# A change to a kernel

A Trainium2 kernel in raw Bass. Each change is traced through the code before it is run; then its result is given, and at the end why.

## The inputs

From the reference program:

~~~python
D_MODEL = 1024
BATCH = 1
SEQ = 512
DEPTH = 2
DEC_BATCH = 8
DEC_SEQ = 16
PAST_LEN = 512
CHUNK = 64
MIX_WIDTH = D_MODEL
RET_HEADS = 4
RET_HEAD_DIM = 64
RET_WIDTH = RET_HEADS * RET_HEAD_DIM
FOX_HEADS = 8
FOX_HEAD_DIM = 64
FOX_WIDTH = FOX_HEADS * FOX_HEAD_DIM
CONV_DIM = MIX_WIDTH - RET_WIDTH - FOX_WIDTH
CONV_W = 3
FFN_CONV_W = 3
D_FF = 256 * ((8 * D_MODEL // 3 + 255) // 256)
FOX_QBLOCK = 128
ROPE_BASE = 10000.0
NORM_EPS = 1e-6
PROJ_SIZES = (RET_WIDTH,) * 4 + (FOX_WIDTH,) * 3 + (FOX_HEADS,) + (CONV_DIM,) * 3
PROJ_DIM = sum(PROJ_SIZES)
kernel_name = "hybrid_streaming_retention_fox_conv"
_drawn_inputs = setup_inputs
def setup_inputs(seed: int = 0) -> dict:
    key = jax.random.key(seed)
    ks = jax.random.split(key, 24)
    f32 = jnp.float32
    nrm = lambda k, shape, sc: jax.random.normal(k, shape, f32) * sc
    return {
        "x_prompt": nrm(ks[0], (BATCH, SEQ, D_MODEL), 1.0),
        "x_sample": nrm(ks[1], (DEC_BATCH, DEC_SEQ, D_MODEL), 1.0),
        "cache_fox_k": nrm(ks[2], (DEPTH, DEC_BATCH, PAST_LEN, FOX_HEADS, FOX_HEAD_DIM), 1.0),
        "cache_fox_v": nrm(ks[3], (DEPTH, DEC_BATCH, PAST_LEN, FOX_HEADS, FOX_HEAD_DIM), 1.0),
        "cache_fox_logf": jax.nn.log_sigmoid(jax.random.uniform(ks[4], (DEPTH, DEC_BATCH, PAST_LEN, FOX_HEADS), f32, 1.0, 6.0)),
        "state_ret": nrm(ks[5], (DEPTH, DEC_BATCH, RET_HEADS, RET_HEAD_DIM, RET_HEAD_DIM), 0.3),
        "state_conv": nrm(ks[6], (DEPTH, DEC_BATCH, CONV_W - 1, CONV_DIM), 1.0),
        "state_ffn_conv": nrm(ks[7], (DEPTH, DEC_BATCH, FFN_CONV_W - 1, D_FF), 1.0),
        "norm_mix": 1.0 + nrm(ks[8], (DEPTH, D_MODEL), 0.02),
        "w_in": nrm(ks[9], (DEPTH, D_MODEL, PROJ_DIM), D_MODEL ** -0.5),
        "ret_gn_gain": 1.0 + nrm(ks[10], (DEPTH, RET_WIDTH), 0.02),
        "fox_q_gain": 1.0 + nrm(ks[11], (DEPTH, FOX_HEADS, FOX_HEAD_DIM), 0.02),
        "fox_k_gain": 1.0 + nrm(ks[12], (DEPTH, FOX_HEADS, FOX_HEAD_DIM), 0.02),
        "fox_f_bias": jax.random.uniform(ks[13], (DEPTH, FOX_HEADS), f32, 1.0, 6.0),
        "conv_w": nrm(ks[14], (DEPTH, CONV_W, CONV_DIM), CONV_W ** -0.5),
        "w_out": nrm(ks[15], (DEPTH, MIX_WIDTH, D_MODEL), MIX_WIDTH ** -0.5),
        "norm_ffn": 1.0 + nrm(ks[16], (DEPTH, D_MODEL), 0.02),
        "w_gate": nrm(ks[17], (DEPTH, D_MODEL, D_FF), D_MODEL ** -0.5),
        "w_up": nrm(ks[18], (DEPTH, D_MODEL, D_FF), D_MODEL ** -0.5),
        "ffn_conv_w": nrm(ks[19], (DEPTH, FFN_CONV_W, D_FF), FFN_CONV_W ** -0.5),
        "w_down": nrm(ks[20], (DEPTH, D_FF, D_MODEL), D_FF ** -0.5),
    }
def setup_inputs(seed=0):
    import zlib
    import numpy as np
    out = dict(_drawn_inputs(seed))
    spreads = {}
    factors = {'ret_gn_gain': 6.532, 'fox_q_gain': 8.0, 'fox_k_gain': 2.873}
    for name, (base, spread) in spreads.items():
        noise = np.random.default_rng([zlib.crc32(name.encode()), seed]).standard_normal(out[name].shape)
        drawn = base * np.exp(spread * noise) if base else spread * noise
        out[name] = __import__('jax').numpy.asarray(drawn.astype(out[name].dtype))
    for name, factor in factors.items():
        out[name] = (out[name] * factor).astype(out[name].dtype)
    return out
~~~

## The kernel

This version passes the check below. Parts that the changes do not touch are left out, as marked.

~~~python
from contextlib import ExitStack
import numpy as np
import concourse.bass as bass
from concourse import mybir
F32 = mybir.dt.float32
F32R = mybir.dt.float32r
BF16 = mybir.dt.bfloat16
ACT = mybir.ActivationFunctionType
ALU = mybir.AluOpType
X = mybir.AxisListType.X
P = 128
D = 1024
KT = D // P
SEQ, NB, NS, PAST = 512, 8, 16, 512
NTOK = SEQ + NB * NS
TT = NTOK // P
TP = SEQ // P
TS = TP
DEPTH = 2
RH, HD, FH = 4, 64, 8
RW, FW, CW = RH * HD, FH * HD, 256
# ... lines 22 to 36 left out
C0 = 2
# ... lines 38 to 62 left out
    par = p // HD
# ... lines 64 to 85 left out
class Banks:
    def __init__(self, full, free):
        self.full, self.free = full, free
        self.n = [0] * 8
        self.jobs = {}
        self.per = None
    def job(self, key, bank):
        assert key not in self.jobs
        self.jobs[key] = (bank, self.n[bank], self.per)
# ... lines 95 to 97 left out
        for _, bank in jobs:
            per[bank] += 1
        self.per = per
        for key, bank in jobs:
# ... lines 102 to 106 left out
        bank, before, per = self.jobs[key]
        v = l * self.n[bank] + (before + 1)
        return v if per is None else v + it * per[bank]
    def bank(self, key):
        return self.jobs[key][0]
    def wait_room(self, eng, key, l, it=None):
        eng.wait_ge(self.free[self.bank(key)], self.count(key, l, it))
    def wait_full_before(self, eng, key, l, it=None):
        eng.wait_ge(self.full[self.bank(key)], self.count(key, l, it) - 1)
    def wait_full(self, eng, key, l, it=None):
        eng.wait_ge(self.full[self.bank(key)], self.count(key, l, it))
    def wait_taken(self, eng, key, l, it=None):
        eng.wait_ge(self.free[self.bank(key)], self.count(key, l, it) + 1)
    def wait_all_taken(self, eng, keys, l):
        last = {self.bank(key): key for key in sorted(keys, key=lambda key: self.jobs[key][1])}
        for key in last.values():
            self.wait_taken(eng, key, l)
def chunk_banks():
    return {0: (3, 4, 5, 6, 7), 1: (1, 0, 2, 3, 4), 2: (5, 6, 7, 2, 1), 3: (3, 4, 0, 5, 6), 4: (7, 1, 2, 3, 4)}
# ... lines 126 to 132 stand in the diff
def fox_units():
    return [(hp, qbs) for hp in range(FH // 2) for qbs in FOX_PARTS]
def fox_offsets(qbs):
    o = 0
    for qb in qbs:
        yield qb, o, P * (qb + 1)
        o += P * (qb + 1)
def fox_stat(n, i, par):
    hp, j = divmod(n, 3)
    return 8 * hp + 2 * ((0, 1, 3)[j] + i) + par
def fox_banks_t(qbs):
    return 1 if qbs == (1,) else 2
# ... lines 145 to 155 stand in the diff
        jobs.append((("po", n), 7))
    return jobs
def down_jobs():
    return [(("d", "loop", nc, t), D_BANKS[5 * nc + t]) for nc in range(2) for t in range(TT)]
def end_jobs():
    return [(("d", "end", nc, t), 3 + (2 * t + nc) % 5) for t in range(TT) for nc in range(2)]
def plan_banks(banks):
# ... lines 163 to 171 left out
        for t in range(TT):
            j((name, t), TURN_BANKS[name][t])
    chunk(0)
    j("taps", 1)
    j(("fl", 0), 0)
    j(("fl", 1), 2)
# ... lines 178 to 189 stand in the diff
    j("rds1", 0)
    j("rso", 2)
    j("rsoT", 0)
    chunk(2)
    chunk(3)
    turns("qT")
    chunk(4)
    turns("kT")
# ... lines 198 to 200 left out
    for n, k in enumerate(("cc_", "ch_", "cb_")):
        for i in range(4):
            j((k, i // 2, i % 2), ((7, 1, 2, 3), (4, 6, 5, 0))[n % 2][i])
    for n, (hp, qbs) in enumerate(fox_units()):
        for par in range(2):
# ... lines 206 to 208 left out
    for n, (hp, qbs) in enumerate(fox_units()):
# ... lines 210 to 214 left out
        for key, b in batch_jobs(n):
# ... lines 216 to 229 left out
    for key, b in end_jobs():
# ... lines 231 to 233 left out
def build(nc, a):
    with ExitStack() as ctx:
# ... lines 236 to 239 left out
        bank = [ctx.enter_context(nc.psum_tensor(f"bank{i}", [P, 512], F32)) for i in range(8)]
        B = Banks([sem(f"full{i}") for i in range(8)], [sem(f"free{i}") for i in range(8)])
# ... lines 242 to 253 left out
        def region(*groups):
            start, ends, out = top[0], [], []
            for g in groups:
                o = start
                for name, shape, dt in g:
                    t, o = at(name, shape, dt, o)
                    out.append(t)
                ends.append(o)
            top[0] = max(ends)
            return out
# ... lines 264 to 283 left out
        pst = own("pst", [P, 2, HD])
# ... lines 285 to 289 left out
        (fqg, fkg, gng, qbd) = region(
            [("fqg", [P, FW], F32), ("fkg", [P, FW], F32), ("gng", [P, RW], F32)],
            [("qbd", [P, 2, P], F32)])
        (gains, os_, ncc) = region(
            [("gains", [P, D], F32)],
            [("os", [P, 4, P], F32), ("ncc", [P, PAST], F32R)])
        eb = own("eb", [P, 2, P], F32R)
        (fqT, fkT, fv, guhi, gulo, gact) = region(
# ... lines 298 to 322 stand in the diff
            [("ps", [P, 2, 640], F32), ("pTs", [P, 2, 640], F32), ("ob", [P, 2, P], F32)])
        oc = ccs
        kcache = (kb, kbo)
        SS, VAR, RS = 0, 8, 16
        FSS, FVAR, FRS = (32, 176), (80, 224), (128, 272)
        GS, GM, GQ, GV, GR = 320, 340, 360, 380, 400
        NM, RSUM, REC = 420, 452, 484
        SB = 516
        def col(c, n=1, rows_=P):
            return small[0:rows_, c:c + n]
# ... lines 333 to 370 left out
        vm_ready = sem("vm_ready")
# ... lines 372 to 456 left out
        def _(sp):
# ... lines 458 to 496 left out
            def first_loads(l, layer):
                sp.dma_start(gains[:, :], a["norm_mix"][bass.ds(layer, 1)].to_broadcast([P, D])).then_inc(gains_in, 16)
# ... lines 499 to 504 left out
            for l in range(DEPTH):
                def one(name):
                    return a[name][bass.ds(l, 1)]
                sp.dma_start(fbias[:, :], one("fox_f_bias").to_broadcast([P, FH])).then_inc(foxg_in, 16)
                sp.dma_start(rows[0:16, 0:CW], one("state_conv").rearrange("o b w c -> (o b w) c")).then_inc(rows_in, 16)
                sp.dma_start(rows[0:16, CW:], one("state_ffn_conv").rearrange("o b w c -> (o b w) c")).then_inc(rows_in, 16)
                sp.dma_start(rows[16:19, 0:CW], one("conv_w").rearrange("o w c -> (o w) c")).then_inc(rows_in, 16)
                sp.dma_start(rows[16:19, CW:], one("ffn_conv_w").rearrange("o w c -> (o w) c")).then_inc(rows_in, 16)
# ... lines 513 to 618 left out
        def _(pool):
            for b in range(8):
                pool.sem_inc(B.free[b], 1)
# ... lines 622 to 628 left out
            def rsqrt(ss, var, rs, n, scale, done):
                pool.tensor_scalar(col(var, n), col(ss, n), scale, EPS, ALU.mult, ALU.add)
                pool.drain()
                pool.tensor_tensor(col(rs, n), col(var, n), mhalf[:, 0:n], ALU.pow).then_inc(done, 1)
# ... lines 633 to 637 left out
            for l in range(DEPTH):
# ... lines 639 to 643 left out
                for t in range(TT):
# ... lines 645 to 647 left out
                    pool.tensor_tensor(kw[:, t, :].rearrange("p (h d) -> p h d", h=RH),
                                       n2[:, t % 2, 256:512].rearrange("p (h d) -> p h d", h=RH),
                                       K("kdec").rearrange("p (t h) -> p t h", t=TT)[:, t, :].unsqueeze(2).to_broadcast([P, RH, HD]),
                                       ALU.mult).then_inc(kw_ready, 1)
# ... lines 652 to 701 left out
                for b in range(NB):
                    if b >= 2:
                        B.wait_full(pool, ("sn", b - 2), l)
# ... lines 705 to 734 left out
        def _(act):
# ... lines 736 to 739 left out
            def upto(n, l):
                while split_to[0] <= n:
                    if split_to[0] >= SLOTS or l == 0:
                        wait_used(act, split_to[0] - SLOTS, l)
                    elif split_to[0] == 0:
                        B.wait_full(act, ("u", "loop", 1, 1), l - 1, PAIRS - 2)
                    else:
                        B.wait_full(act, ("d", "end", split_to[0] - 1, TT - 1), l - 1)
                    split(split_to[0], l)
                    split_to[0] += 1
# ... lines 750 to 752 left out
            def norm(which, l, splits):
                for t in range(TT + 1):
                    if t < TT:
# ... lines 756 to 759 left out
                        act.activation(xn[:, t % 2, :], x[:, t, :], ACT.Square, accum_out=col(SS + t)).then_inc(sumsq, 1)
# ... lines 761 to 773 left out
            for l in range(DEPTH):
                split_to[0] = 0
                def evac(key, out, l, it=None, view=None):
                    B.wait_full(act, key, l, it)
                    src = bank[B.bank(key)][:, :] if view is None else view(bank[B.bank(key)])
                    act.activation(out, src, ACT.Copy).then_inc(B.free[B.bank(key)], 1)
# ... lines 780 to 782 left out
                upto(FL + 1, l)
                evac("taps", taps[:, :, :], l, view=lambda b: b[:, 0:NCT * NTAP].rearrange("p (c n) -> p c n", c=NCT))
                upto(C0 + 4, l)
                for half in range(2):
                    evac(("fl", half), flr[:, half * HALF:(half + 1) * HALF], l, view=lambda b: b[0:FH, 0:HALF])
                upto(C0 + 6, l)
                def turned(name, dst, n, l):
                    for t in range(TT):
                        evac((name, t), dst[:, :, t * P:(t + 1) * P], l, view=quad)
                        if t in (1, 3):
                            upto(n + t - 1, l)
                turned("rt", rT, C0 + 7, l)
                for t in range(TT):
                    B.wait_full(act, ("c", 1, t), l)
# ... lines 797 to 803 stand in the diff
                act.wait_ge(gn_d, l + 1)
                act.activation(gnsq[:, :, :], gnd[:, :, :], ACT.Square).then_inc(gn_sq, 1)
                for c in (2, 3):
                    k_ = C0 + 4 * c + 3
                    upto(k_ + 2, l)
                    for t in range(TT):
# ... lines 810 to 813 left out
                        act.activation(tA[:, t % 2, :], bank[B.bank(("c", c, t))][:, :], ACT.Square).then_inc(fsq, 1)
                        if t == 1:
                            upto(k_ + 3, l)
                    turned(*(("qT", fqT) if c == 2 else ("kT", fkT)), k_ + 4, l)
                    if c == 2:
                        act.wait_ge(fl_z, l * 2 + 1)
                        act.activation(n1[:, 80:120], n1[:, 40:80], ACT.Exp, scale=-1.0).then_inc(fl_e, 1)
                        act.wait_ge(fl_z, l * 2 + 2)
                        act.activation(n1[:, 160:200], n1[:, 120:160], ACT.Ln).then_inc(fl_e, 1)
# ... lines 823 to 828 left out
                for key, dst, r_, r0 in (("cs", ncp, 8, 32), ("cc", ncc, 64, 64)):
# ... lines 830 to 832 left out
                    act.activation(nct[r0:r0 + r_, :], bk[r0:r0 + r_, :], ACT.Copy, scale=-1.0).then_inc(nct_ready, 1)
# ... lines 834 to 842 left out
                units = fox_units()
                NU = len(units)
                for n in range(NU + 3):
                    if n < NU:
                        hp, qbs = units[n]
# ... lines 848 to 856 left out
                        for par in range(2):
# ... lines 858 to 862 left out
                            ins.then_inc(B.free[B.bank(key)], 1)
                    if 2 <= n < NU + 2:
                        m = n - 2
                        hp, qbs = units[m]
# ... lines 867 to 871 left out
                    if n >= 3 and n % 3 == 2:
                        key = ("fo", n // 3 - 1)
                        B.wait_full(act, key, l)
                        act.activation(hhi[:, 1 + n // 3, 0:SEQ], bank[B.bank(key)][:, :], ACT.Copy).then_inc(cat_hi, 1)
# ... lines 876 to 881 left out
                def step(n):
# ... lines 883 to 887 left out
                    if n < NB:
                        act.wait_ge(smax, l * NB + n + 1)
                        o = SB + 8 * (n % 2)
                        for key, c0, n_, acc in ((("ss", n), 0, 512, 3), (("sn", n), 512, P, 4)):
                            act.activation(ps[:, n % 2, c0:c0 + n_], bank[B.bank(key)][:, 0:n_], ACT.Exp, bias=col(o + 2),
                                           accum_out=col(o + acc)).then_inc(B.free[B.bank(key)], 1)
# ... lines 894 to 896 left out
                act.activation(hhi[:, 2:6, SEQ:], os_[:, :, :], ACT.Copy).then_inc(cat_hi, 1)
                upto(G0 - 1, l)
                norm(1, l, {0: G0, 2: G0 + 1, 3: G0 + 2})
                def gate(tag, it=None):
                    for i in range(4):
# ... lines 902 to 911 left out
                        ins.then_inc(B.free[B.bank(key)], 1)
# ... lines 913 to 920 left out
                with act.Fori(0, PAIRS - 1) as it:
                    split_loop(2, l, it)
                    B.wait_room(act, ("d", "loop", 0, 1), l, it)
                    act.activation(guhi[:, :, :], gu[:, :, :], ACT.Copy).then_inc(gu_hi, 1)
# ... lines 925 to 934 left out
                act.activation(guhi[:, :, :], gu[:, :, :], ACT.Copy).then_inc(gu_hi, 1)
                for g in range(6):
                    B.wait_full(act, ("last", g), l)
                    act.activation(lrows[:, g * 512:(g + 1) * 512], bank[B.bank(("last", g))][0:NLAST, :],
                                   ACT.Copy).then_inc(B.free[B.bank(("last", g))], 1)
        @block.vector
        def _(dve):
            split_to = [0]
            def split(n, l, it=None):
                dve.wait_ge(hi_split, nth(n, l, it))
                s_, w_ = slot(n), width(n)
                dve.tensor_tensor(wlo[:, s_, 0:w_], raw[:, s_, 0:w_], whi[:, s_, 0:w_].bitcast(F32),
                                  ALU.subtract).then_inc(lo_split, 1)
            def upto(n, l):
                while split_to[0] <= n:
                    split(split_to[0], l)
                    split_to[0] += 1
            def lo(out, full_, hi):
                return dve.tensor_tensor(out, full_, hi.bitcast(F32), ALU.subtract)
            def norm(which, l, splits, before=lambda t: None):
                for t in range(TT + 1):
                    before(t)
                    if t < TT:
# ... lines 958 to 960 left out
                        dve.scalar_tensor_tensor(out=xn[:, t % 2, :], in0=x[:, t, :], scalar=col(RS + t), in1=gains[:, :],
                                                 op0=ALU.mult, op1=ALU.mult).then_inc(xn_ready, 1)
                    if t > 0:
                        for g in range(2):
                            key = ("hT", which, t - 1, g)
                            dve.wait_ge(h_hi, l * (4 * TT) + which * (2 * TT) + 2 * (t - 1) + g + 1)
                            lo(hlo[:, 4 * g:4 * g + 4, (t - 1) * P:t * P],
                               bank[B.bank(key)][:, :].rearrange("p (k n) -> p k n", k=4),
                               hhi[:, 4 * g:4 * g + 4, (t - 1) * P:t * P]).then_inc(B.free[B.bank(key)], 1)
# ... lines 970 to 973 left out
            def add_last(t, l):
                for c in range(2):
                    key = ("d", "end", c, t)
                    B.wait_full(dve, key, l)
                    dve.tensor_tensor(x[:, t, 512 * c:512 * c + 512], x[:, t, 512 * c:512 * c + 512],
                                      bank[B.bank(key)][:, :], ALU.add).then_inc(B.free[B.bank(key)], 1)
# ... lines 980 to 985 left out
            dve.tensor_copy(sel[:, :, :], small[:, 536:544].unsqueeze(2).to_broadcast([P, FH, P])).then_inc(sel_ready, 1)
            for l in range(DEPTH):
# ... lines 988 to 998 left out
                for t in range(TT):
# ... lines 1000 to 1011 left out
                    dve.tensor_tensor(tb[:, :, 1, :], xh[:, :, 0, :], sin.to_broadcast([P, 8, 32]),
                                      ALU.mult).then_inc(B.free[B.bank(key)], 1)
# ... lines 1014 to 1018 left out
                    nv = n2[:, t % 2, :].rearrange("p (h s d) -> p h s d", h=8, s=2)
                    dve.tensor_tensor(nv[:, :, 0, :], tav[:, :, 0, :], tb[:, :, 0, :], ALU.subtract)
                    dve.tensor_tensor(nv[:, :, 1, :], tav[:, :, 1, :], tb[:, :, 1, :], ALU.add).then_inc(rot_ready, 1)
                    if t in (0, 3):
                        upto(C0 + 6 + t // 3, l)
                upto(C0 + 10, l)
                dve.wait_ge(dec_in, l * 32 + 32)
                dve.wait_ge(kw_ready, l * TT + TT)
                B.wait_full(dve, "flT", l)
# ... lines 1028 to 1045 stand in the diff
                for h in range(RH):
                    if h == 2:
                        dve.wait_ge(vm_used, l * 2 + 1)
                    if h == 3:
                        B.wait_full(dve, "rds0", l)
                    dve.tensor_tensor(vm[:, h % 2, :].rearrange("p (b e) -> p b e", b=NB),
                                      rv[:, TS, h * HD:(h + 1) * HD].unsqueeze(1).to_broadcast([P, NB, HD]),
                                      K("bmask")[:, 0:NB].unsqueeze(2).to_broadcast([P, NB, HD]),
                                      ALU.mult).then_inc(vm_ready, 1)
                B.wait_full(dve, "rso", l)
                for hp in range(2):
                    key = f"rds{hp}"
                    dve.scalar_tensor_tensor(out=s0[:, hp, :], in0=s0[:, hp, :], scalar=K("g16")[:, hp:hp + 1],
# ... lines 1059 to 1077 stand in the diff
                dve.tensor_reduce(col(GV, 20), gnsq[:, :, :], X, ALU.add).then_inc(gn_v, 1)
                upto(C0 + 12, l)
                dve.wait_ge(gn_r, l + 1)
                dve.tensor_tensor(gnsq[:, :, :], gnd[:, :, :], col(GR, 20).unsqueeze(2).to_broadcast([P, 20, HD]), ALU.mult)
                dve.drain()
                dve.wait_ge(gs_ready, l + 1)
                dve.tensor_tensor(gs[:, :, :].rearrange("p t c -> p (t c)"), gnsq[:, :, :].rearrange("p g d -> p (g d)"),
                                  gs[:, :, :].rearrange("p t c -> p (t c)"), ALU.mult).then_inc(oret, 1)
                for c in (2, 3):
                    i = c - 2
                    k_ = C0 + 4 * c + 3
                    upto(k_ + 2, l)
                    gain = fqg if c == 2 else fkg
                    for t in range(TT + 1):
                        if t < TT:
                            dve.wait_ge(fsq, l * (2 * TT) + i * TT + t + 1)
                            dve.tensor_reduce(col(FSS[i] + 8 * t, 8), heads(tA[:, t % 2, :]), X, ALU.add).then_inc(fss, 1)
                        if t > 0:
# ... lines 1096 to 1099 left out
                            dve.tensor_tensor(heads(n1[:, :]), heads(bank[B.bank(key)][:, :]),
                                              col(FRS[i] + 8 * s_, 8).unsqueeze(2).to_broadcast([P, FH, HD]),
                                              ALU.mult).then_inc(B.free[B.bank(key)], 1)
                            dve.drain()
                            if s_ >= 2:
                                B.wait_full(dve, ("qT" if c == 2 else "kT", s_ - 2), l)
# ... lines 1106 to 1112 left out
                            dve.tensor_tensor(n2[:, s_ % 2, :], n1[:, :], gain[:, :], ALU.mult).then_inc(fn_ready, 1)
# ... lines 1114 to 1116 left out
                    if c == 2:
                        _, az, e, u_, lnu, d_, r_, q_, w_, o_ = (n1[:, 40 * i:40 * i + 40] for i in range(10))
                        z = lf[:, :, :].rearrange("p t h -> p (t h)")
                        dve.drain()
                        dve.scalar_tensor_tensor(out=az, in0=z, scalar=-1.0, in1=z, op0=ALU.mult, op1=ALU.max).then_inc(fl_z, 1)
                        dve.wait_ge(fl_e, l * 2 + 1)
                        dve.tensor_scalar(u_, e, 1.0, None, ALU.add).then_inc(fl_z, 1)
# ... lines 1124 to 1143 left out
                        dve.tensor_tensor(lexp[:, :].rearrange("p (b h) -> p b h", h=FH),
                                          lf[:, TS, :].unsqueeze(1).to_broadcast([P, 16, FH]),
                                          K("bmask").unsqueeze(2).to_broadcast([P, 16, FH]), ALU.mult).then_inc(lexp_ready, 1)
                upto(C0 + 19 + 3, l)
                dve.wait_ge(nct_ready, l * 3 + 1)
                dve.scalar_tensor_tensor(out=ncp[32:40, :], in0=bank[B.bank("cs")][32:40, :], scalar=-1.0,
                                         in1=nct[32:40, :].bitcast(F32), op0=ALU.mult,
                                         op1=ALU.subtract).then_inc(B.free[B.bank("cs")], 1)
                dve.wait_ge(nct_ready, l * 3 + 2)
                dve.tensor_copy(ctot[:, :], bank[B.bank("cc")][:, PAST - 1:PAST])
                dve.scalar_tensor_tensor(out=ncc[64:128, :], in0=bank[B.bank("cc")][64:128, :], scalar=-1.0,
                                         in1=nct[64:128, :].bitcast(F32), op0=ALU.mult,
                                         op1=ALU.subtract).then_inc(B.free[B.bank("cc")], 1)
                dve.drain()
                B.wait_full(dve, "cn", l)
                dve.tensor_scalar(wcn[:, :], bank[B.bank("cn")][:, 0:P], ctot[:, 0:1], -1.0, ALU.add,
                                  ALU.mult).then_inc(B.free[B.bank("cn")], 1)
# ... lines 1161 to 1166 left out
                def mul_bank(out_of, key, other):
                    ft, half = key[-2:]
                    for c0, c1, t0 in token_pieces(half):
                        src = bank[B.bank(key)][:, c0:c1]
                        t1 = None if t0 is None else t0 + c1 - c0
                        ins = dve.tensor_tensor(out_of(ft, t0, t1), by_batch(src) if t0 is None else src, other(ft, t0, t1),
# ... lines 1173 to 1182 left out
                def conv(out, u, ft, tap):
                    ins = dve.tensor_scalar(out[:, ft, 0:NY], u[:, ft, 0:NY], tap(0), None, ALU.mult)
                    for j in (1, 2):
                        dve.drain()
                        ins = dve.scalar_tensor_tensor(out=out[:, ft, :], in0=u[:, ft, j:j + NY], scalar=tap(j),
# ... lines 1188 to 1192 left out
                for i in range(4):
# ... lines 1194 to 1196 left out
                    mul_bank(in_padded(upad), key, plain(ccs)).then_inc(B.free[B.bank(key)], 1)
# ... lines 1198 to 1203 left out
                for i in range(4):
                    key = ("cb_", i // 2, i % 2)
                    B.wait_full(dve, key, l)
                    mul_bank(plain(oc), key, conv_out(ycv)).then_inc(B.free[B.bank(key)], 1)
                units = fox_units()
                NU = len(units)
                for n in range(NU + 4):
                    if n < NU:
                        hp, qbs = units[n]
# ... lines 1213 to 1223 left out
                    if 1 <= n < NU + 1:
                        m = n - 1
                        hp, qbs = units[m]
# ... lines 1227 to 1236 left out
                    if n >= 4 and n % 3 == 0:
                        hp = n // 3 - 2
                        key = ("fo", hp)
                        dve.wait_ge(cat_hi, l * HIS + 2 + hp)
                        lo(hlo[:, 2 + hp, 0:SEQ], bank[B.bank(key)][:, :],
                           hhi[:, 2 + hp, 0:SEQ]).then_inc(B.free[B.bank(key)], 1)
                for g in range(3):
# ... lines 1244 to 1246 left out
                    lo(hlo[:, 0:2, 256 * g:256 * g + w_], bank[B.bank(key)][:, :].rearrange("p (r c) -> p r c", r=2)[:, :, 0:w_],
                       hhi[:, 0:2, 256 * g:256 * g + w_]).then_inc(B.free[B.bank(key)], 1)
                def step(n):
                    if n < NB:
                        for p_ in (1, 3):
                            key = ("kt", n, p_)
                            B.wait_full(dve, key, l)
                            dve.tensor_copy(kT[:, p_, :], bank[B.bank(key)][:, :]).then_inc(B.free[B.bank(key)], 1)
                    if n >= 1:
# ... lines 1256 to 1265 left out
                        ins.then_inc(B.free[B.bank(key)], 1)
# ... lines 1267 to 1289 left out
                lo(hlo[:, 2:6, SEQ:], os_[:, :, :], hhi[:, 2:6, SEQ:]).then_inc(cat_lo, 1)
                def add(key, c, t, it=None):
                    B.wait_full(dve, key, l, it)
                    dve.tensor_tensor(x[:, t, 512 * c:512 * c + 512], x[:, t, 512 * c:512 * c + 512],
                                      bank[B.bank(key)][:, :], ALU.add).then_inc(B.free[B.bank(key)], 1)
# ... lines 1295 to 1306 left out
                def gate_conv(tag, ft, it=None):
# ... lines 1308 to 1312 left out
                    conv(gact, gpad, ft, lambda j: ftap[:, ft, j:j + 1]).then_inc(gconv, 1)
                def product(wait, done):
                    dve.drain()
                    dve.wait_ge(gsilu, done)
                    for i in range(4):
                        wait(i)
                        mul_bank(plain(gu), ("u", "pro", i // 2, i % 2), conv_out(gact)).then_inc(B.free[U_BANKS[i]], 1)
# ... lines 1320 to 1323 left out
                with dve.Fori(0, PAIRS - 1) as it:
# ... lines 1325 to 1328 left out
                    lo(gulo[:, :, :], gu[:, :, :], guhi[:, :, :]).then_inc(gu_ready, 1)
# ... lines 1330 to 1343 left out
                lo(gulo[:, :, :], gu[:, :, :], guhi[:, :, :]).then_inc(gu_ready, 1)
# ... lines 1345 to 1348 left out
        def _(pe):
            ident = K("ident")
            identb = maskb[:, 0:P]
            def mm(out, lhsT, rhs, start, stop):
                return pe.matmul(out, lhsT=lhsT, rhs=rhs, start=start, stop=stop, skip_group_check=True)
# ... lines 1354 to 1357 left out
            def fill(ins, key):
                ins.then_inc(B.full[B.bank(key)], 1)
# ... lines 1360 to 1398 left out
            def transposes(key, parts, l, it=None):
                B.wait_room(pe, key, l, it)
                if parts[0][1].shape[0] < P:
                    apart(pe)
                for dst, src in parts:
                    ins = pe.transpose(dst, src, ident[0:src.shape[0], 0:src.shape[0]])
                fill(ins, key)
# ... lines 1406 to 1433 left out
            for l in range(DEPTH):
# ... lines 1435 to 1448 left out
                for i in range(2):
                    ready(FL + i, l)
                    s_ = slot(FL + i)
                    for half in range(2):
# ... lines 1453 to 1460 left out
                        if i == 1:
                            fill(ins, key)
# ... lines 1463 to 1467 left out
                transposes("flT", [(bank[B.bank("flT")][:, t * FH:(t + 1) * FH], flr[:, t * P:(t + 1) * P])
                                   for t in range(TT)], l)
                B.wait_all_taken(pe, [("rt", t) for t in range(TT)] + [("c", 1, t) for t in range(TT)], l)
                units = ret_units()
                pieces = iter([(i, t) for i in range(3) for t in range(3)])
                def chunk2(i, tiles, l):
                    tm_slab(C0 + 8 + i, i, i == 3, (hhi, hlo), 2, 2 * i, [("c", 2, t) for t in range(TT)], l, tiles=tiles)
                def piece(l):
# ... lines 1476 to 1527 stand in the diff
                        ins.then_inc(vm_used, 1)
                    else:
                        fill(ins, key)
                piece(l)
                pe.wait_ge(qw_ready, l + 1)
                pe.wait_ge(s0_in, l * 64 + 64)
# ... lines 1534 to 1547 stand in the diff
                transposes("rsoT", [(bank[B.bank("rsoT")][:, hp * P:(hp + 1) * P], rso[:, hp * P:(hp + 1) * P])
                                    for hp in range(2)], l)
                chunk2(0, [TS], l)
                for i in (1, 2):
                    chunk2(i, [3, TS], l)
                chunk2(3, range(TT), l)
                chunk(3, l, "qT", lambda t: pe.wait_ge(fn_ready, l * (2 * TT) + t + 1))
                chunk(4, l, "kT", lambda t: pe.wait_ge(fn_ready, l * (2 * TT) + TT + t + 1))
                pe.wait_ge(lf_ready, l + 1)
                B.wait_room(pe, "cs", l)
                for i in range(TP):
                    ins = mm(bank[B.bank("cs")][0:40, P * i:], lfx[:, i, :], K("tri")[:, 384:896 - P * i], i == 0, i == TP - 1)
                fill(ins, "cs")
# ... lines 1561 to 1573 left out
                B.wait_all_taken(pe, [(name, t) for name in ("qT", "kT") for t in range(TT)]
                                 + [("c", 4, t) for t in range(TT)], l)
                units = fox_units()
                NU = len(units)
                for n in range(NU + 3):
                    if n < NU:
                        hp, qbs = units[n]
# ... lines 1581 to 1602 left out
                    if n >= 3:
                        m = n - 3
                        hp, qbs = units[m]
# ... lines 1606 to 1624 left out
                def step(n):
# ... lines 1626 to 1633 left out
                    if 1 <= n <= NB:
                        B.wait_taken(pe, ("ss", n - 1), l)
                        B.wait_taken(pe, ("sn", n - 1), l)
# ... lines 1637 to 1647 left out
                    if n < NB:
                        pe.wait_ge(q_ready, l * NB + n + 1)
                        for p_ in (2, 3):
                            B.wait_taken(pe, ("kt", n, p_), l)
# ... lines 1652 to 1754 left out
~~~

## The check

Each version is built for the chip and then run in the instruction-level simulator with its race detector on. The run must end, and the outputs must be finite and agree with the reference within bounds. A version can fail by a data race, a semaphore race, a deadlock, NaN or inf, wrong values, a read of memory that it has not written, or a refusal by the build. The simulator fills memory that was never written with NaN and refuses most reads of bytes that still belong to an earlier tile. The race detector takes semaphore waits and drains, with what follows from them, as order. Queue order serves between TensorE's matmuls and transposes, except in the row-tile case below; on another engine it does not order a compute instruction's write after an earlier compute instruction's read, whatever the distance. It also counts as data races, when nothing orders them, two engines on one PSUM bank and 32-partition quadrant, reads included; two matmuls from different row tiles of one tiling mode into one bank and quadrant; and two Pool instructions in which different Q7 cores both read or both write the same 16 partitions, the cores being counted from each operand's start partition. A wait on an engine's compute instruction covers its earlier compute instructions. Most reads of SBUF or PSUM bytes last written under another tensor's name are refused, padding included.

## Change 1, to the kernel above

~~~diff
--- before.py
+++ after.py
@@ -126,7 +126,9 @@
 TURNS = {0: (0, 1), 1: (2, 3), 2: (4,)}
 TURN_BANKS = {"rt": (5, 6, 7, 5, 6), "qT": (7, 2, 1, 7, 2), "kT": (0, 5, 6, 0, 5)}
 def ret_units():
-    return [(h, jb) for h in range(RH) for jb in range(TP)]
+    return [(hp, jb) for hp in range(RH // 2) for jb in range(TP)]
+RET_S = ((0, 1), (2, 3))
+RT_END = 4 * NTOK + 2 * TT * RW
 FOX_PARTS = ((1,), (2, 0), (3,))
 FOX_S = ((4, 5), (6, 0))
 FOX_T = (7, 3)
@@ -145,11 +147,12 @@
 D_BANKS = (4, 5, 6, 7, 4, 5, 6, 7, 4, 5)
 U_BANKS = (6, 7, 4, 5)
 STEPS = NB + 2
+K_BANKS = (0, 1, 3)
 def batch_jobs(n):
     jobs = []
     if n < NB:
-        jobs += [(("kt", n, p), p % 2) for p in range(4)]
-        jobs += [(("ss", n), 2 + n % 2), (("sn", n), 4)]
+        jobs += [(("kt", n, p), K_BANKS[(4 * n + p) % 3]) for p in range(4)]
+        jobs += [(("ss", n), 2), (("sn", n), 4)]
     if 1 <= n <= NB:
         jobs += [(("pt", n - 1), 6), (("so", n - 1), 5)]
     if n >= 1:
@@ -178,12 +181,14 @@
     chunk(1)
     turns("rt")
     j("flT", 7)
-    for n, u in enumerate(ret_units()):
-        j(("rs", u), n % 2)
-        if n == 0:
-            j(("ro", 0), 3)
-            j(("ro", 1), 4)
+    for n, (hp, jb) in enumerate(ret_units()):
+        for par in range(2):
+            j(("rs", n, par), RET_S[n % 2][par])
+        if jb == 0:
+            j(("rop", hp), 4)
     j("rst", 0)
+    for hp in range(2):
+        j(("ro", hp), 3 + hp)
     j("rss0", 1)
     j("rss1", 0)
     j("rds0", 1)
@@ -298,25 +303,27 @@
             [("fqT", [P, 4, NTOK], F32), ("fkT", [P, 4, NTOK], F32), ("fv", [P, TT, FW], F32)],
             [("guhi", [P, 2, NTOK], F32R), ("gulo", [P, 2, NTOK], F32R), ("gact", [P, 2, NY], F32)])
         gs = own("gs", [P, TT, RW])
-        (rT, kw, rv, decp, decs, s0, kb, kT, vb, _, pTf, rows, gpad, gu, _, lrows) = region(
+        (rT, kw, rv, decp, decs, s0, kb, kT, vb, _, pTf, _, vm, rows, gpad, gu, _, lrows) = region(
             [("rT", [P, 4, NTOK], F32), ("kw", [P, TT, RW], F32), ("rv", [P, TT, RW], F32),
              ("decp", [P, RH, SEQ], F32), ("decs", [P, RH, P], F32), ("s0", [P, 2, NB * HD], F32)],
             [("kb", [P, 4, FW], F32), ("kT", [P, 4, PAST], F32), ("vb", [P, 2, 4, FW], F32)],
             [("below", [P, 4, FW], F32), ("pTf", [P, 2, 2, 512], F32)],
+            [("to_decp", [P, RT_END], F32), ("vm", [P, 2, 512], F32)],
             [("rows", [NTAP, CW + DFF], F32)],
             [("gpad", [P, 2, PADDED], F32), ("gu", [P, 2, NTOK], F32), ("gap", [P, 512], F32),
              ("lrows", [NLAST, CW + DFF], F32)])
-        (upad, ccs, kbo, flr, gnd, gnsq, lc, lcd, lexp, nct) = region(
+        (upad, ccs, kbo, flr, gnd, gnsq, _, roT, lc, lcd, lexp, nct) = region(
             [("upad", [P, 2, PADDED], F32), ("ccs", [P, 2, NTOK], F32)],
             [("kbo", [P, 4, FW], F32)],
             [("flr", [FH, NTOK], F32)],
             [("gnd", [P, TT * RH, HD], F32), ("gnsq", [P, TT * RH, HD], F32)],
+            [("to_gnsq", [P, TT * RH * HD], F32), ("roT", [P, 2, SEQ], F32)],
             [("lc", [P, 4, 64], F32), ("lcd", [P, 4, 2, 64], F32), ("lexp", [P, P], F32),
              ("nct", [P, 512], F32R)])
-        (xn, tA, n2, n1, ptr, vm, rso, qw, ycv, pf, ps, pTs, ob) = region(
+        (xn, tA, n2, n1, ptr, rso, qw, ycv, pf, ps, pTs, ob) = region(
             [("xn", [P, 2, D], F32)],
             [("tA", [P, 2, 512], F32), ("n2", [P, 2, 512], F32), ("n1", [P, 512], F32)],
-            [("ptr", [P, 3, 512], F32), ("vm", [P, 2, 512], F32), ("rso", [P, 2 * P], F32),
+            [("ptr", [P, 2, 2, 512], F32), ("rso", [P, 2 * P], F32),
              ("qw", [P, 2, P], F32)],
             [("ycv", [P, 2, NY], F32)],
             [("pf", [P, 3, 2, 512], F32)],
@@ -797,7 +804,10 @@
                     bk = bank[B.bank(("c", 1, t))]
                     act.activation(gs[:, t, :], bk[:, 256:512], ACT.Silu).then_inc(silu_ready, 1)
                     act.activation(rv[:, t, :], bk[:, 0:256], ACT.Copy).then_inc(B.free[B.bank(("c", 1, t))], 1)
+                upto(C0 + 9, l)
+                evac(("rop", 0), roT[:, 0, :], l)
                 upto(C0 + 10, l)
+                evac(("rop", 1), roT[:, 1, :], l)
                 evac("rst", pst[:, :, :], l, view=lambda b: b[:, 0:2 * HD].rearrange("p (c n) -> p c n", c=2))
                 evac("rso", rso[:, :], l, view=lambda b: b[:, 0:2 * P])
                 upto(C0 + 11, l)
@@ -1028,18 +1038,19 @@
                 dve.wait_ge(foxg_in, l * 64 + 64)
                 dve.tensor_tensor(lf[:, :, :], bank[B.bank("flT")][:, 0:40].rearrange("p (t h) -> p t h", t=TT),
                                   fbias[:, :].unsqueeze(1).to_broadcast([P, TT, FH]), ALU.add).then_inc(B.free[B.bank("flT")], 1)
-                for n, (h, jb) in enumerate(ret_units()):
+                for n, (hp, jb) in enumerate(ret_units()):
                     N = SEQ - P * jb
-                    key = ("rs", (h, jb))
-                    B.wait_full(dve, key, l)
-                    dve.tensor_tensor(ptr[:, n % 3, 0:N], bank[B.bank(key)][:, 0:N], decp[:, h, 0:N],
-                                      ALU.mult).then_inc(B.free[B.bank(key)], 1)
+                    for par in range(2):
+                        key = ("rs", n, par)
+                        B.wait_full(dve, key, l)
+                        dve.tensor_tensor(ptr[:, n % 2, par, 0:N], bank[B.bank(key)][:, 0:N], decp[:, 2 * hp + par, 0:N],
+                                          ALU.mult).then_inc(B.free[B.bank(key)], 1)
                 dve.tensor_tensor(qw[:, :, :], rT[:, 0:2, SEQ:], K("qdec").rearrange("p (c n) -> p c n", c=2),
                                   ALU.mult).then_inc(qw_ready, 1)
                 for par in range(2):
                     key = f"rss{par}"
                     B.wait_full(dve, key, l)
-                    dve.tensor_tensor(ptr[:, 1, :].rearrange("p (c r n) -> p c r n", c=2, r=2)[:, :, par, :],
+                    dve.tensor_tensor(ptr[:, 0, 0, :].rearrange("p (c r n) -> p c r n", c=2, r=2)[:, :, par, :],
                                       bank[B.bank(key)][:, 0:2 * P].rearrange("p (c n) -> p c n", c=2),
                                       decs[:, :, :].rearrange("p (c r) n -> p c r n", r=2)[:, :, par, :],
                                       ALU.mult).then_inc(B.free[B.bank(key)], 1)
@@ -1059,19 +1070,27 @@
                                              in1=bank[B.bank(key)][:, :], op0=ALU.mult,
                                              op1=ALU.add).then_inc(B.free[B.bank(key)], 1)
                 dve.drain().then_inc(s_new, 1)
-                srcs = ((("ro", 0), 0, 8), (("ro", 1), 8, 8), ("rsoT", 16, 4))
-                def group(key, n):
-                    return bank[B.bank(key)][:, 0:n * HD].rearrange("p (g d) -> p g d", g=n)
-                for key, g0, n in srcs:
+                def by_pair(ap, hp):
+                    return ap.rearrange("p (t h r) -> p t h r", t=TP, h=2)[:, :, hp, :]
+                for hp in range(2):
+                    key = ("ro", hp)
                     B.wait_full(dve, key, l)
-                    dve.tensor_reduce(col(GS + g0, n), group(key, n), X, ALU.add)
+                    dve.tensor_reduce(by_pair(col(GS, 16), hp),
+                                      bank[B.bank(key)][:, :].rearrange("p (t r d) -> p t r d", t=TP, r=2), X, ALU.add)
+                B.wait_full(dve, "rsoT", l)
+                dve.tensor_reduce(col(GS + 16, 4), bank[B.bank("rsoT")][:, 0:4 * HD].rearrange("p (g d) -> p g d", g=4), X, ALU.add)
                 dve.drain()
                 dve.tensor_scalar(col(GM, 20), col(GS, 20), 1.0 / HD, None, ALU.mult)
                 dve.drain()
-                for key, g0, n in srcs:
-                    dve.tensor_tensor(gnd[:, g0:g0 + n, :], group(key, n),
-                                      col(GM + g0, n).unsqueeze(2).to_broadcast([P, n, HD]),
+                for hp in range(2):
+                    key = ("ro", hp)
+                    dve.tensor_tensor(gnd[:, 0:16, :].rearrange("p (t h r) d -> p t h r d", t=TP, h=2)[:, :, hp],
+                                      bank[B.bank(key)][:, :].rearrange("p (t r d) -> p t r d", t=TP, r=2),
+                                      by_pair(col(GM, 16), hp).unsqueeze(3).to_broadcast([P, TP, 2, HD]),
                                       ALU.subtract).then_inc(B.free[B.bank(key)], 1)
+                dve.tensor_tensor(gnd[:, 16:20, :], bank[B.bank("rsoT")][:, 0:4 * HD].rearrange("p (g d) -> p g d", g=4),
+                                  col(GM + 16, 4).unsqueeze(2).to_broadcast([P, 4, HD]),
+                                  ALU.subtract).then_inc(B.free[B.bank("rsoT")], 1)
                 dve.drain().then_inc(gn_d, 1)
                 upto(C0 + 11, l)
                 dve.wait_ge(gn_sq, l + 1)
@@ -1476,52 +1495,61 @@
                     i, t = next(pieces)
                     chunk2(i, [t], l)
                 for n in range(len(units) + 1):
-                    if n % 2 == 0 and 0 < n <= 12:
+                    if 1 <= n <= 6:
                         piece(l)
                     if n < len(units):
-                        h, jb = units[n]
-                        r0 = 64 * (h % 2)
-                        key = ("rs", (h, jb))
-                        B.wait_room(pe, key, l)
-                        fill(mm(bank[B.bank(key)][:, 0:SEQ - P * jb], rT[r0:r0 + 64, 2 + h // 2, jb * P:jb * P + P],
-                                rT[r0:r0 + 64, h // 2, jb * P:SEQ], True, True), key)
+                        hp, jb = units[n]
+                        for par in range(2):
+                            r0 = 64 * par
+                            key = ("rs", n, par)
+                            B.wait_room(pe, key, l)
+                            fill(mm(bank[B.bank(key)][:, 0:SEQ - P * jb], rT[r0:r0 + 64, 2 + hp, jb * P:jb * P + P],
+                                    rT[r0:r0 + 64, hp, jb * P:SEQ], True, True), key)
                     if n > 0:
                         m = n - 1
-                        h, jb = units[m]
-                        B.wait_taken(pe, ("rs", (h, jb)), l)
-                        if m == 0:
-                            B.wait_room(pe, ("ro", 0), l)
-                            B.wait_room(pe, ("ro", 1), l)
-                        for ib in range(jb, TP):
-                            c0 = (ib % 2) * 256 + h * HD
-                            key = ("ro", ib // 2)
-                            ins = mm(bank[B.bank(key)][:, c0:c0 + HD], ptr[:, m % 3, (ib - jb) * P:(ib - jb + 1) * P],
-                                     rv[:, jb, h * HD:(h + 1) * HD], m == 0 and ib % 2 == 0, h == RH - 1 and ib == jb)
-                            if h == RH - 1 and ib == jb and ib % 2:
-                                fill(ins, key)
+                        hp, jb = units[m]
+                        for par in range(2):
+                            B.wait_taken(pe, ("rs", m, par), l)
+                        key = ("rop", hp)
+                        if jb == 0:
+                            B.wait_room(pe, key, l)
+                        for par in range(2):
+                            h = 2 * hp + par
+                            ins = mm(bank[B.bank(key)][64 * par:64 * par + 64, jb * P:SEQ], rv[:, jb, h * HD:(h + 1) * HD],
+                                     ptr[:, m % 2, par, 0:SEQ - P * jb], jb == 0, jb == TP - 1)
+                        if jb == TP - 1:
+                            fill(ins, key)
                 pe.wait_ge(kw_ready, l * TT + TT)
                 B.wait_room(pe, "rst", l)
-                for h in range(RH):
-                    r0 = 64 * (h % 2)
+                for hp in range(2):
                     for t in range(TP):
-                        ins = mm(bank[B.bank("rst")][r0:r0 + 64, (h // 2) * HD:(h // 2 + 1) * HD], kw[:, t, h * HD:(h + 1) * HD],
-                                 rv[:, t, h * HD:(h + 1) * HD], t == 0, t == TP - 1)
+                        for par in range(2):
+                            c = slice((2 * hp + par) * HD, (2 * hp + par + 1) * HD)
+                            ins = mm(bank[B.bank("rst")][64 * par:64 * par + 64, hp * HD:(hp + 1) * HD], kw[:, t, c], rv[:, t, c],
+                                     t == 0, t == TP - 1)
                 fill(ins, "rst")
                 piece(l)
+                for hp in range(2):
+                    B.wait_taken(pe, ("rop", hp), l)
+                    key = ("ro", hp)
+                    transposes(key, [(bank[B.bank(key)][:, t * P:(t + 1) * P], roT[:, hp, t * P:(t + 1) * P])
+                                     for t in range(TP)], l)
                 for par in range(2):
-                    r0 = 64 * par
-                    key = f"rss{par}"
-                    B.wait_room(pe, key, l)
-                    for hp in range(2):
+                    B.wait_room(pe, f"rss{par}", l)
+                for hp in range(2):
+                    for par in range(2):
+                        r0 = 64 * par
+                        key = f"rss{par}"
                         ins = mm(bank[B.bank(key)][:, hp * P:(hp + 1) * P], rT[r0:r0 + 64, 2 + hp, SEQ:],
                                  rT[r0:r0 + 64, hp, SEQ:], True, True)
-                    fill(ins, key)
+                        if hp == 1:
+                            fill(ins, key)
                 piece(l)
                 for h in range(RH):
                     r0 = 64 * (h % 2)
                     key = f"rds{h // 2}"
-                    pe.wait_ge(vm_ready, l * RH + h + 1)
                     if h % 2 == 0:
+                        pe.wait_ge(vm_ready, l * RH + h + 2)
                         B.wait_room(pe, key, l)
                     ins = mm(bank[B.bank(key)][r0:r0 + 64, :], kw[:, TS, h * HD:(h + 1) * HD], vm[:, h % 2, :], True, True)
                     if h % 2 == 0:
@@ -1534,14 +1562,19 @@
                 for par in range(2):
                     B.wait_taken(pe, f"rss{par}", l)
                 B.wait_room(pe, "rso", l)
-                for h in range(RH):
-                    r0 = 64 * (h % 2)
-                    out = bank[B.bank("rso")]
-                    c0 = (h // 2) * P
-                    mm(out[r0:r0 + 64, c0:c0 + P], rv[:, TS, h * HD:(h + 1) * HD], ptr[:, 1, h * P:(h + 1) * P], h < 2, False)
+                out = bank[B.bank("rso")]
+                for hp in range(2):
+                    for par in range(2):
+                        h, r0 = 2 * hp + par, 64 * par
+                        mm(out[r0:r0 + 64, hp * P:(hp + 1) * P], rv[:, TS, h * HD:(h + 1) * HD], ptr[:, 0, 0, h * P:(h + 1) * P],
+                           hp == 0, False)
+                for hp in range(2):
                     for b in range(NB):
-                        ins = mm(out[r0:r0 + 64, c0 + b * NS:c0 + (b + 1) * NS], s0[r0:r0 + 64, h // 2, b * HD:(b + 1) * HD],
-                                 qw[r0:r0 + 64, h // 2, b * NS:(b + 1) * NS], False, b == NB - 1)
+                        c0 = hp * P + b * NS
+                        for par in range(2):
+                            r0 = 64 * par
+                            ins = mm(out[r0:r0 + 64, c0:c0 + NS], s0[r0:r0 + 64, hp, b * HD:(b + 1) * HD],
+                                     qw[r0:r0 + 64, hp, b * NS:(b + 1) * NS], False, b == NB - 1)
                 fill(ins, "rso")
                 chunk2(0, [3], l)
                 B.wait_taken(pe, "rso", l)
~~~

### Trace

1. Hunks in order.
 - `ret_units` gives 8 pairs (hp, jb); `RET_S`, `RT_END` are new.
 - `K_BANKS`: `kt` rotates over banks 0, 1, 3; `ss` stays on bank 2.
 - `plan_banks`: `rs` keyed (n, par) on 0/1 or 2/3, `rop` on bank 4, `ro` on 3 and 4 after `rst`.
 - Regions: `vm` moves over `decp`, `roT` follows `gnsq`, `ptr` becomes [P, 2, 2, 512].
 - ScalarE: `upto(C0 + 9)`, evacuation of `rop` 0, `upto(C0 + 10)`, evacuation of `rop` 1.
 - VectorE: paired decay products, `rss` into `ptr[:, 0, 0]`, group norm over pair-major `ro`.
 - TensorE: paired score matmuls, transposed output in `rop`, transposes into `ro`, reordered `rst`, `rss`, `rso`, and a later `vm_ready` count.

2. Unit counts. `RH // 2` times `TP` is 2 × 4 = 8 units. `if 1 <= n <= 6` gives six pieces, as the former n = 2, 4, ..., 12 did. One each follows `rst`, `rss` and `rds`, making the nine in `pieces`. No StopIteration arises, and slabs C0+8 and C0+9 are the ones consumed inside the loop.

3. `rs` banks. Unit 0 writes banks 0 and 1, unit 1 banks 2 and 3, unit 7 banks 2 and 3. par 0 contracts partitions 0-63 and par 1 contracts 64-127, so they are different row tiles. par 0 always lands in bank 0 or 2 and par 1 in 1 or 3, so they never share a bank within the loop. `wait_room` separates reuse. Closed.

4. `rop` values. `rv[:, jb, ...]` as stationary gives M = 64 output rows at 64·par, K = 128, moving width 512, 384, 256, 128 for jb = 0 to 3, into columns `jb * P:SEQ`. `start` holds at jb = 0 for each par; the Trainium skill says a first matmul clears flags for its bank over the quadrants it writes. par 0 covers quadrants 0-1 and par 1 quadrants 2-3, so neither clears the other. The sum is correct.

5. `ro` layout. A transpose of `roT[:, hp, t*128:...]` puts (r d) along columns t*128, matching `"p (t r d)"`. `by_pair` selects t, h, r from 16 columns, that is index 4t + 2·hp + par, the former `g = 4*ib + h`. Closed. The transpose into bank 4 waits `wait_taken(("rop", 1))` and `wait_room`.

6. `ptr` reuse. Unit n writes `n % 2`, so unit 2 overwrites what unit 0's `rop` matmul reads. Before unit 2's product VectorE waits for `rs` of unit 2, which TensorE issues after unit 0's `rop` matmuls (issued at n = 1). The Trainium skill says MATMULs complete in program order, so that wait covers them. `rss` writes `ptr[:, 0, 0]` after waits on fills later than unit 6's matmul. Closed.

7. `vm` over `decp`. `RT_END` = 4·640 + 2·5·256 = 5120 floats, the end of `rv`, so `vm` lies on `decp` heads 0 and 1. Is the VectorE write ordered after VectorE's own reads of `decp`? Those products increment `free`; TensorE takes `wait_taken(("rs", m, par))` for all units before it fills `rss`, and VectorE waits on `rss` before writing `vm`. Ordered. The next layer's load of `decp` stands in lines left out.

8. `vm_ready`. TensorE waits l·4 + 2 at h = 0 and l·4 + 4 at h = 2. VectorE writes h = 0, 1 freely, h = 2 after `vm_used` from h = 0, h = 3 after `rds0`, filled at h = 1. No cycle here.

9. `kt` rotation. For n = 0 the banks are 0, 1, 3, 0; for n = 1 they are 1, 3, 0, 1. `so`, `pt`, `ss`, `sn` use 5, 6, 2, 4. Nothing overlaps these three in the printed jobs. Evacuation keys go through `B.bank(key)`, so counts follow the plan.

10. Space. `ptr` (8192) + `rso` (1024) + `qw` (1024) is 10240 bytes, below the `pf` group's 12288, so that region does not grow. `roT` adds 4096 bytes after 10240 of `gnd` and `gnsq`. The total cannot be formed from the printed lines.

11. ScalarE order around the new evacuation. `turned("rt", rT, C0 + 7, l)` calls `upto(n + t - 1, l)` at t = 1 and t = 3, that is C0+7 and C0+9. The added `upto(C0 + 9, l)` is therefore empty. Next ScalarE does `evac(("rop", 0), ...)`, whose first line is `B.wait_full(act, key, l, it)`. Only afterwards comes `upto(C0 + 10, l)`, which makes the high half of slab C0+10. Who needs that slab before `rop` 0 is full?

12. VectorE has, unchanged before the units, `upto(C0 + 10, l)`, then the `dec_in`, `kw_ready` and `flT` waits. Its `upto` runs `while split_to[0] <= n`, so it includes slab C0+10. Each `split` begins `dve.wait_ge(hi_split, nth(n, l, it))` and then subtracts `whi`. VectorE therefore stops at slab C0+10 until ScalarE has split it. ScalarE's `split` body stands in lines left out. But its `upto` issues `split(split_to[0], l)` in order, and VectorE's wait is on the semaphore named for it.

13. Could ScalarE have split slab C0+10 sooner? The printed calls before it reach FL+1, C0+4, C0+6, C0+7 and C0+9. Both the `turned` body and the loop for `("c", 1, t)` are printed whole, and neither goes further. The splits of the first `norm` are left out. They precede `upto(FL + 1, l)` and the rising thresholds after it, so reaching C0+10 there would make all of those calls empty.

14. TensorE's side. At n = 0 it fills `("rs", 0, 0)` and `("rs", 0, 1)`. At n = 1 it runs piece (0, 0) on slab C0+8, fills unit 1's scores, then meets `B.wait_taken(pe, ("rs", m, par), l)` with m = 0. That count comes from VectorE's product, `.then_inc(B.free[...], 1)`, which stands behind `upto(C0 + 10, l)`. `("rop", 0)` is filled only at `jb == TP - 1`, that is m = 3, n = 4.

15. The cycle in layer 0: ScalarE waits for full `rop` 0 before splitting slab C0+10. VectorE waits for that split before unit 0's product. TensorE waits for that product before it can fill `rop` 0. No other engine supplies any of the three: the split of slab C0+10 is ScalarE's, the `rs` release is VectorE's and the fill of `rop` 0 is TensorE's. Before the change ScalarE ran `upto(C0 + 10, l)` first and only then waited for `rst`, so the loop did not close. The stop does not depend on timing.

16. Weighing. The arithmetic, banks, layouts and buffer reuse examined close. Unseen lines leave the `decp` reload and the space total open, but the cycle of steps 11 to 15 is met in the first layer on every schedule. The forecast is a deadlock, with ScalarE at `rop` 0, VectorE at `hi_split` for slab C0+10 and TensorE at `rs` 0.

Verdict before the run: it deadlocks (chance of passing: 4 in 100).

### Result

The version deadlocked.

~~~text
DeadlockException: Deadlock detected!
simulate(): machine quiescent with 7 timeline(s) still parked — deadlock:
  Core 0: ACT waits for PE, PE waits for ACT.
  The program has branches, so an instruction said to be still to come may never run.
  Core 0: ACT is stuck at I-1448 (Activation, kernel.py:786): full4 (Sem104) is 2 and must be >= 3. PE I-5030 (Matmult, kernel.py:1372) would add 1, but comes 37 instructions after I-4981, where PE is stuck; 65 more instructions would add to it.
  Core 0: PE is stuck at I-4981 (EventSemaphore, just before kernel.py:1372): free0 (Sem108) is 7 and must be >= 8. ACT I-1455 (Activation, kernel.py:786) would add 1, but comes 4 instructions after I-1448, where ACT is stuck; 77 more instructions would add to it.
  Core 0: DVE is stuck at I-2684 (TensorTensor, kernel.py:956): hi_split (Sem130) is 12 and must be >= 13. ACT I-1451 (Activation, kernel.py:746) would add 1, but comes 2 instructions after I-1448, where ACT is stuck; 83 more instructions would add to it.
  Core 0: SP is stuck at I-194 (DMACopy, kernel.py:536): free0 (Sem108) is 7 and must be >= 12. ACT I-1455 (Activation, kernel.py:786) would add 1, but comes 4 instructions after I-1448, where ACT is stuck; 77 more instructions would add to it.
  Core 0: PL is stuck at I-777 (EventSemaphore, just before kernel.py:637): gn_v (Sem166) is 0 and must be >= 1. DVE I-2753 (TensorReduce, kernel.py:1097) would add 1, but comes 41 instructions after I-2684, where DVE is stuck; 1 more instruction would add to it.
~~~

## Trying a fix

Step 15 found it. ACT's `full4` wait, 2 of 3, is `rop` 0; DVE's `hi_split`, 12 of 13, is slab C0+10; PE's `free0`, 7 of 8, is `rs` (0, 0). The repair must restore `upto(C0 + 10, l)` ahead of the first `rop` evacuation.

~~~diff
--- before.py
+++ after.py
@@ -805,7 +805,6 @@
                     act.activation(gs[:, t, :], bk[:, 256:512], ACT.Silu).then_inc(silu_ready, 1)
                     act.activation(rv[:, t, :], bk[:, 0:256], ACT.Copy).then_inc(B.free[B.bank(("c", 1, t))], 1)
-                upto(C0 + 9, l)
+                upto(C0 + 10, l)
                 evac(("rop", 0), roT[:, 0, :], l)
-                upto(C0 + 10, l)
                 evac(("rop", 1), roT[:, 1, :], l)
                 evac("rst", pst[:, :, :], l, view=lambda b: b[:, 0:2 * HD].rearrange("p (c n) -> p c n", c=2))
~~~

ScalarE now splits slab C0+10 before any `rop` wait, in the position it had before the change, so VectorE reaches the products and TensorE can fill `rop` 0. The `rop`, `rst` and `rso` evacuations follow TensorE's order of filling. No count or space changes. The risk is a second fault hidden behind the stop: the `decp` reload over `vm`, or the `kt` and `ss` banks, whose users stand partly in left-out lines. Chance of passing: 80 in 100.

The patched version passed the check.

The pass confirms the cycle and the cure: the slab's split no longer waits behind `rop` 0. The patched version was not run on a chip. The patch gives up only the issue of the `rop` 0 evacuation ahead of that split; the `upto(C0 + 9, l)` it drops was empty. Reading `free0` as `rs` (0, 0) leaned on left-out bank jobs, though the code's order agrees. No other printed place needs mending.

## Why change 1 failed

The deciding rule is that each engine meets its blocking waits in program order; the code and the message show it. Before the change, `upto(C0 + 10, l)` stood ahead of every evacuation that depended on VectorE's score products, which protected these lines. The message's two-engine summary leaves out VectorE, the third link. These waits would hang a chip too; not run.

The trace in hindsight. Steps 1 and 10 are false on one point: `to_gnsq` is 1280 floats, 5120 bytes, the length of `gnd` alone, so `roT` lies over `gnsq`, ends at byte 9216 of the group's 10240 and adds none; the verdict does not rest on this. Steps 11 to 15 decided it and hold. Step 13 rested on the left-out splits of the first `norm`; the value 12 of `hi_split` confirms it. Steps 7 and 10 left the `decp` reload and the space total open. The patched version keeps both layouts and passes, which settles them, the `decp` reload for the simulator only. No second fault showed.

To carry over. When a change adds an evacuation wait to an engine that also prepares weight slabs, check that every slab split which the filling of that bank depends on, directly or through another engine, is issued earlier on the waiting engine.
